# A change to a kernel

A Trainium2 kernel in raw Bass. Each change is traced through the code before it is run; then its result is given, and at the end why.

## The inputs

From the reference program:

~~~python
D_MODEL = 2048
BATCH = 1
SEQ = 256
DEPTH = 2
N_MIXERS = 2
POOL_WINDOWS = (2, 4, 8, 16)
N_POOL_GROUPS = 4
POOL_GROUP_DIM = D_MODEL // N_POOL_GROUPS
ATTN_PATTERNS = ((128, 1), (512, 4), (2048, 16))
N_ATTN_GROUPS = 3
HEAD_DIM = 128
N_SLOTS = 8
GROUP_WIDTH = N_SLOTS * HEAD_DIM
QKV_WIDTH = 3 * N_ATTN_GROUPS * GROUP_WIDTH
BLOCK = 128
N_TOTAL_HEADS = N_ATTN_GROUPS * N_SLOTS
D_FF = 4 * D_MODEL
LN_EPS = 1e-5
DEEPNORM_ALPHA = (2 * DEPTH) ** 0.25
DEEPNORM_BETA = (8 * DEPTH) ** -0.25
N_POOL_LAYERS = (DEPTH + 1) // 2
N_ATTN_LAYERS = DEPTH // 2
DEPTH_2 = 1
MIX_WIDTH = D_MODEL
SSM_WIDTH = MIX_WIDTH // 2
SSM_GROUP = 16
SSM_GROUPS = SSM_WIDTH // SSM_GROUP
SSM_STATE = 64
DT_MIN = 1e-3
DT_MAX = 1e-1
QK_NOPE_DIM = 128
QK_ROPE_DIM = 64
V_HEAD_DIM = 128
MLA_WIDTH = MIX_WIDTH - SSM_WIDTH
MLA_HEADS = MLA_WIDTH // V_HEAD_DIM
Q_LORA_RANK = D_MODEL // 4
KV_LORA_RANK = D_MODEL // 8
ROPE_THETA = 10000.0
Q_BLOCK = 128
CONV_WIDTH = 3
RMS_EPS = 1e-6
def setup_inputs(seed=0):
    out = dict(first_inputs(seed))
    for name, value in second_inputs(seed + 1).items():
        if name != "x":
            out[name + "_2"] = value
    return out
def setup_inputs(seed=0):
    import zlib
    import numpy as np
    out = dict(_drawn_inputs(seed))
    spreads = {}
    factors = {'attn_norm_w_2': 3.322,
     'ssm_lambda_re_2': 200.0,
     'ssm_lambda_im_2': 32.088,
     'ssm_log_dt_2': 35.856,
     'ssm_b_re_2': 44.576,
     'ssm_b_im_2': 45.088,
     'ssm_c_re_2': 44.448,
     'ssm_c_im_2': 44.68,
     'ssm_b_glu_2': 3.357}
    for name, (base, spread) in spreads.items():
        noise = np.random.default_rng([zlib.crc32(name.encode()), seed]).standard_normal(out[name].shape)
        drawn = base * np.exp(spread * noise) if base else spread * noise
        out[name] = __import__('jax').numpy.asarray(drawn.astype(out[name].dtype))
    for name, factor in factors.items():
        out[name] = (out[name] * factor).astype(out[name].dtype)
    return out
~~~

## The kernel

This version passes the check below. Parts that the changes do not touch are left out, as marked.

~~~python
from contextlib import ExitStack
import concourse.bass as bass
from concourse import mybir
F32 = mybir.dt.float32
F32R = mybir.dt.float32r
I32 = mybir.dt.int32
ALU = mybir.AluOpType
ACT = mybir.ActivationFunctionType
AX = mybir.AxisListType
P = 128
T = 256
D = 2048
DT = D // P
FF = 4 * D
FF2 = 5632
HID = 512
SLOTS = 4
CW = 2048
# ... lines 19 to 33 left out
SCAN_DVE = 12
STAGES = (("pool_in", 4), ("pool_group", 1), ("pool_out", 4), ("mlp0", 32), ("attn", 24), ("attn_out", 2),
          ("mlp1", 32), ("mixer", 11), ("ffn", 33))
QUAD, N_QUADS = {}, 0
for _name, _n in STAGES:
    QUAD[_name] = N_QUADS
    N_QUADS += _n
BLOCK, _b = {}, 0
for _name, _n in (("pool_in", 4), ("pool_group", 4), ("mlp0", 16), ("mlp1", 16), ("proj", 4), ("ffn", 22)):
    BLOCK[_name] = _b
    _b += _n
UNITS, _u = {}, 4
for _name, _n in (("pool_out", 4), ("mlp0", 64), ("attn_out", 4), ("mlp1", 64), ("ffn", 44)):
    UNITS[_name] = _u
    _u += 2 * _n
TAIL, _t = {}, 0
for _name, _n in (("pool_out", 1), ("mlp0", 4), ("attn_out", 2), ("mlp1", 4), ("out_mla", 2), ("ffn", 4)):
# ... lines 51 to 56 stand in the diff
            ("ffn_conv_w_2", 3 * 2 * FF2 // P), ("ffn_conv_b_2", 2 * FF2 // P))
FEAT, N_FEAT = {}, 0
for _name, _n in FEATURES:
    FEAT[_name] = N_FEAT
# ... lines 61 to 67 left out
LO0, _l = {}, 0
for _name, _n in (("mix0", 4), ("mlp0", 4), ("mix1", 4), ("attn2", 4), ("q", 1), ("kv", 1), ("mla", 2), ("ffn2", 4)):
    LO0[_name] = _l
    _l += _n
TOKEN = {c: i for i, c in enumerate([("mix0", 0), ("mix0", 1), ("mlp0", 0), ("mlp0", 1), ("mix1", 0), ("mix1", 1), ("mlp1", 0), ("attn2", 0),
                                     ("mlp1", 1), ("attn2", 1), ("ffn2", 0), ("ffn2", 1), ("final", 0), ("final", 1)])}
TURNED = {n: i for i, n in enumerate(("mix0", "mlp0", "mix1", "attn2", "ffn2"))}
GAIN = {"mix0": ("ln_mix_g", 0, "ln_mix_b", 0), "mlp0": ("ln_mlp_g", 0, "ln_mlp_b", 0), "mix1": ("ln_mix_g", DT, "ln_mix_b", DT),
# ... lines 76 to 91 left out
PLACE = {c: (QUAD["mixer"] + i // SLOTS, i % SLOTS) for i, c in enumerate(MIXER)}
# ... lines 93 to 95 left out
class Steps:
    def __init__(self, eng, sem):
        self.eng, self.sem, self.n, self.it, self.per = eng, sem, 0, None, 0
    def __call__(self, ins):
        ins.then_inc(self.sem, 1)
        self.n += 1
    def settle(self):
        if self.it is None:
            self.eng.wait_ge(self.sem, self.n)
        else:
            self.eng.wait_ge(self.sem, self.it * self.per + self.n)
# ... lines 107 to 112 left out
def build(nc, x_t, x_rows, gain_rows, weights, ssm_compact, ssm_skip, features, consts, dist_table, ssm_lam, positions, out):
    with ExitStack() as ctx:
        def sem(name):
            return ctx.enter_context(nc.semaphore(name))
# ... lines 117 to 144 left out
        whi = sb("whi", [P, SLOTS, CW], F32R)
        wlo = sb("wlo", [P, SLOTS, CW], F32R)
        resid = sb("resid", [P, 2, D])
        arena = (nc.sbuf_base + 31) // 32 * 32 + 256
        def at(name, kib, shape, dt=F32):
            return nc.alloc_sbuf_tensor_at(name, shape, dt, offset=arena + int(kib * 1024))
        x_pair = at("x_pair", 0, [P, 2, DT, T], F32R)
        xhi, xlo = x_pair[:, 0], x_pair[:, 1]
# ... lines 153 to 167 left out
        hid = at("hid", 48, [P, 4, T])
        hid_hi = at("hid_hi", 52, [P, 4, T], F32R)
        hid_lo = at("hid_lo", 56, [P, 4, T], F32R)
        last_hi = at("last_hi", 60, [P, 4, T], F32R)
        last_lo = at("last_lo", 64, [P, 4, T], F32R)
        end_hi = at("end_hi", 84, [P, 4, T], F32R)
# ... lines 174 to 179 stand in the diff
        prob_t = at("prob_t", 67.5, [P, N_GROUPS, 384])
        dist = at("dist", 73.5, [P, N_GROUPS, 384])
        b_wide = at("b_wide", 78, [P, 2, 2, STEP, 32])
        c_wide = at("c_wide", 80, [P, 2, 2, STEP + 1, 32])
# ... lines 184 to 220 left out
        ps = ctx.enter_context(nc.psum_tensor("ps", [P, 8, 512], F32))
# ... lines 222 to 225 left out
        def block_ps(b):
            return ps[:, 2 * b:2 * b + 2, :].rearrange("p b (h t) -> p (b h) t", t=T)
        def wait_used(eng, q, s=SLOTS - 1):
            eng.wait_ge(chunk_used, q * SLOTS + (SLOTS + s + 1))
        def up_quad(q0, g, per):
            return q0 if isinstance(g, int) and g == 0 else g * per + (q0 - 1)
# ... lines 232 to 235 left out
        def ccol(name, a=0, n=None, rows=P):
            n = dict(CONSTS)[name] - a if n is None else n
            return const[0:rows, CONST[name] + a:CONST[name] + a + n]
        landed = [sem(f"landed{i}") for i in range(SLOTS)]
        hi_ready, lo_ready, chunk_used = sem("hi_ready"), sem("lo_ready"), sem("chunk_used")
        x_landed = [sem(f"x_landed{i}") for i in range(4)]
        table_landed, lam_landed, out_landed = sem("table_landed"), sem("lam_landed"), sem("out_landed")
        ones_ready = sem("ones_ready")
        x_hi_ready, x_lo_ready, resid_landed, resid_ready = sem("x_hi_ready"), sem("x_lo_ready"), sem("resid_landed"), sem("resid_ready")
        tail_done, tok_var, tok_std, tok_xc, tok_turned, tok_y, x_scaled, row_used = (
            sem(n) for n in ("tail_done", "tok_var", "tok_std", "tok_xc", "tok_turned", "tok_y", "x_scaled", "row_used"))
# ... lines 247 to 252 stand in the diff
        y_hi, y_lo, powers_ready = sem("y_hi"), sem("y_lo"), sem("powers_ready")
        norm_sq, norm_var, norm_std, norm_y, norm_hi, norm_lo = (
            sem(n) for n in ("norm_sq", "norm_var", "norm_std", "norm_y", "norm_hi", "norm_lo"))
        qkv_copied, v_turned, v_ready = sem("qkv_copied"), sem("v_turned"), sem("v_ready")
        scores_done, shift_ready, exp_done, prob_ready = sem("scores_done"), sem("shift_ready"), sem("exp_done"), sem("prob_ready")
        turned, turned_copied, head_done, head_hi, head_lo = (sem(n) for n in ("turned", "turned_copied", "head_done", "head_hi", "head_lo"))
        compact_landed, skip_landed, job_ready, job_turned, job_lags, job_copied, lags_copied, inner_ready, tables_stored, inner_stored = (
            sem(n) for n in ("compact_landed", "skip_landed", "job_ready", "job_turned", "job_lags", "job_copied", "lags_copied",
                             "inner_ready", "tables_stored", "inner_stored"))
        drive_landed = [sem(f"drive_landed{i}") for i in range(3)]
        read_landed, fill_free = sem("read_landed"), sem("fill_free")
        angles_ready, trig_ready, table_ready = sem("angles_ready"), sem("trig_ready"), sem("table_ready")
        drive_done, state_copied, scan_done, scan_rest_done, y_done, y_ready = (
            sem(n) for n in ("drive_done", "state_copied", "scan_done", "scan_rest_done", "y_done", "y_ready"))
        ssm_sq, ssm_var, ssm_root, ssm_high, ssm_low, y_other = (sem(n) for n in ("ssm_sq", "ssm_var", "ssm_root", "ssm_high", "ssm_low", "y_other"))
        gelu_sq, gelu_arg, gelu_sig, gelu_ready, gelu_hi_ready, gelu_lo_ready, glu_sig, gated = (
            sem(n) for n in ("gelu_sq", "gelu_arg", "gelu_sig", "gelu_ready", "gelu_hi_ready", "gelu_lo_ready", "glu_sig", "gated"))
        m_q, m_q_copied, m_kv_copied, rope_done, rope_ready, m_score, m_shift, m_exp, m_prob, m_turned, m_pt, m_out, m_out_copied = (
            sem(n) for n in ("m_q", "m_q_copied", "m_kv_copied", "rope_done", "rope_ready", "m_score", "m_shift", "m_exp", "m_prob",
                             "m_turned", "m_pt", "m_out", "m_out_copied"))
        act_steps, dve_steps, pool_steps = sem("act_steps"), sem("dve_steps"), sem("pool_steps")
# ... lines 274 to 340 left out
        def copy_y(op, hf, n, rest):
            a, k = n // 4, n % 4
            banks, tiles = (slice(4, 6), slice(0, 4)) if hf == 0 else (slice(6, 7), slice(4, 6)) if rest else (slice(7, 8), slice(6, 8))
# ... lines 344 to 348 left out
        def _(sp):
            def load(q, s, width=CW):
                sp.wait_ge(lo_ready, q * SLOTS + (s + 1))
                sp.dma_start(raw[:, s, 0:width],
                             weights[bass.ds(q * SLOTS + s, 1), :, 0:width].rearrange("a p c -> p (a c)")).then_inc(landed[s], 16)
# ... lines 354 to 393 left out
            sp.wait_ge(norm_lo, LO0["attn2"] + 4)
# ... lines 395 to 407 left out
            sp.wait_ge(norm_lo, LO0["ffn2"] + 4)
# ... lines 409 to 418 left out
        def _(act):
            step = Steps(act, act_steps)
            def hi1(q, s, width=CW):
                act.wait_ge(landed[s], q * 16 + 16)
                act.wait_ge(chunk_used, q * SLOTS + (s + 1))
                act.activation(whi[:, s, 0:width], raw[:, s, 0:width], ACT.Copy).then_inc(hi_ready, 1)
            def hi4(q, widths=(CW,) * 4):
                for s in range(SLOTS):
                    hi1(q, s, widths[s])
# ... lines 428 to 433 left out
            def norm_squares(name, src):
                act.wait_ge(norm_lo, LO0[name])
# ... lines 436 to 440 left out
            def norm_root(name):
                k = NORM[name]
                act.wait_ge(norm_lo, LO0[name])
# ... lines 444 to 456 left out
            def x_piece(name, y, p):
                n = 4 * TURNED[name] + p + 1
                gain, g0, bias, b0 = GAIN[name]
                if LO0[name] + p >= 2:
                    act.wait_ge(norm_lo, LO0[name] + max(0, p - 1))
# ... lines 462 to 471 left out
                act.activation(xhi[:, 4 * p:4 * p + 4, :], y[:, p % 2], ACT.Copy).then_inc(norm_hi, 1)
# ... lines 473 to 491 left out
            def table_out(j, last=False):
                act.wait_ge(inner_stored, j * 16 + 16)
                load_skip(j)
                act.wait_ge(job_turned, j + 1)
                act.activation(drive_out[:].rearrange("p e r c -> p (e r c)"), ps[:, 2, :], ACT.Copy).then_inc(job_copied, 1)
                act.wait_ge(job_lags, j + 1)
                for i in range(STEP):
                    rows = slice(32 * i, 32 * i + 32)
                    ins = act.activation(lag_out[rows, :, 32 * i:P], ps[rows, 3, 0:256].rearrange("p (e c) -> p e c", e=2)[:, :, 0:P - 32 * i],
                                         ACT.Copy)
                ins.then_inc(lags_copied, 1)
                act.wait_ge(job_copied, j + 2)
                pairs = bass.ds(j * 2, 2)
                act.dma_start(drive_dram[pairs].rearrange("e p c -> p e c"), drive_out[:].rearrange("p e r c -> p e (r c)")).then_inc(tables_stored, 16)
                for r in range(2):
                    ins = act.dma_start(read_dram[pairs, :, r * P:r * P + P].rearrange("e p c -> p e c"),
                                        c_wide[:, :, r, 1:STEP + 1, :].rearrange("p e k c -> p e (k c)")).then_inc(tables_stored, 16)
                if not last:
                    load_compact(j + 1)
            def inner_store(j):
                act.wait_ge(inner_ready, j + 1)
                act.dma_start(read_dram[bass.ds(j * 2, 2), :, 2 * P:3 * P].rearrange("e p c -> p e c"), inner_out[:]).then_inc(inner_stored, 16)
            def mlp(name, tables=False):
# ... lines 515 to 525 stand in the diff
                    act.wait_ge(hidden_ready, g + (h0 + 1))
                    if not last and not (isinstance(g, int) and g == 0):
                        wait_used(act, g * 2 + q0)
                    act.activation(last_hi[:] if last else hid_hi[:], hid[:], ACT.Copy).then_inc(hidden_hi, 1)
                hi4(q0 + 1)
                activate(0)
                split(0)
# ... lines 533 to 553 stand in the diff
            act.dma_start(lam[:], ssm_lam).then_inc(lam_landed, 16)
            act.dma_start(pos_i, positions.partition_broadcast(ROPE)).then_inc(lam_landed, 16)
            act.wait_ge(lam_landed, 32)
            act.activation(par[:, 0, :], lam[:, 2, :], ACT.Exp).then_inc(trig_ready, 1)
            act.wait_ge(angles_ready, 1)
            act.activation(par[:, 1, :], par[:, 1, :], ACT.Exp).then_inc(trig_ready, 1)
            for p in range(4):
                act.wait_ge(x_landed[p], 16)
                act.activation(xhi[:, 4 * p:4 * p + 4, :], x_in[:, 4 * p:4 * p + 4, :], ACT.Copy).then_inc(x_hi_ready, 1)
# ... lines 563 to 567 left out
            hi4(0)
# ... lines 569 to 575 left out
            def copy_u(b):
                wait_used(act, b)
                act.activation(u_pad[:, bass.ds(b, 1), :, PAD:PAD + T].rearrange("p a n t -> p (a n) t"),
                               block_ps(b % 2), ACT.Copy).then_inc(block_free, 1)
# ... lines 580 to 585 left out
            def mixed_high(g):
                grp = 3 - g
                act.wait_ge(block_free, 2 + BLOCK["pool_group"] + g + 1)
                act.activation(xhi[:, 4 * grp:4 * grp + 4, :], u_pad[:, g, :, PAD:PAD + T], ACT.Copy).then_inc(y_hi, 1)
# ... lines 590 to 702 left out
            def copy_u(b):
# ... lines 704 to 709 left out
                ins.then_inc(block_free, 1)
            def copy_in(b):
                wait_used(act, *PLACE["proj", 4 * b + 3 if b < 3 else 14])
                n = 4 if b == 2 else 3
                act.activation(mix_in[:, 4 * b - 8:4 * b - 8 + n, :], block_ps(b % 2)[:, 0:n, :], ACT.Copy).then_inc(block_free, 1)
# ... lines 715 to 825 left out
            hi_mixer(34, 35)
            norm_root("mla")
            norm_high("mla", mla_hi)
            hi_mixer(35, 43)
# ... lines 830 to 841 stand in the diff
                act.wait_ge(conv_done, g * 2 + 1)
                act.activation(gate_sig[:], conv[:, 0:4, :], ACT.Sigmoid).then_inc(sig_ready, 1)
            def ffn_split(g, last=False):
                act.wait_ge(hidden_ready, g + (h0 + 1))
                if not last and not (isinstance(g, int) and g == 0):
                    wait_used(act, g * 3 + (q0 + 1))
                act.activation(end_hi[:] if last else hid_hi[:], hid[:], ACT.Copy).then_inc(hidden_hi, 1)
            def group(g, q, last=False):
                conv_first(g, 0)
                hi1(q, 0)
                gate(g)
                for s in range(1, SLOTS):
                    hi1(q, s)
                conv_first(g, 1)
                if last:
                    ffn_split(g, True)
                hi4(q + 1)
                if not last:
                    ffn_split(g)
# ... lines 861 to 869 left out
        def _(dve):
            step = Steps(dve, dve_steps)
            def lo1(q, s, width=CW):
                dve.wait_ge(hi_ready, q * SLOTS + (s + 1))
                dve.tensor_tensor(wlo[:, s, 0:width], raw[:, s, 0:width], whi[:, s, 0:width].bitcast(F32),
                                  ALU.subtract).then_inc(lo_ready, 1)
            def lo4(q, widths=(CW,) * 4):
                for s in range(SLOTS):
                    lo1(q, s, widths[s])
# ... lines 879 to 882 left out
            def norm(name, gain, src, dst_hi, dst_lo):
# ... lines 884 to 890 left out
                def lo(p):
                    dve.wait_ge(norm_hi, LO0[name] + p + 1)
                    a = slice(p * w, p * w + w)
                    dve.tensor_tensor(dst_lo[:, a, :], y[:, a, :], dst_hi[:, a, :].bitcast(F32), ALU.subtract).then_inc(norm_lo, 1)
# ... lines 895 to 902 left out
            def add_rows(nb, bank, sem_, n):
                r = rows_of(resid, nb)
                return dve.tensor_tensor(r, r, ps[:, bank:bank + 2, :], ALU.add).then_inc(sem_, n)
            def add_half(tt, nb, bank, sem_, value):
                r = row_block(resid, tt, nb)
                dve.tensor_tensor(r, r, ps[:, bank, :], ALU.add).then_inc(sem_, 1)
# ... lines 909 to 912 left out
            def add_block(nb, bank, sem_, n, value):
                add_rows(nb, bank, sem_, n)
# ... lines 915 to 940 left out
            def x_low(name, y, p):
                dve.wait_ge(norm_hi, LO0[name] + p + 1)
                a = slice(4 * p, 4 * p + 4)
                dve.tensor_tensor(xlo[:, a, :], y[:, p % 2], xhi[:, a, :].bitcast(F32), ALU.subtract).then_inc(norm_lo, 1)
            def tail(name, last, sem_, base, y, q, widths=(CW,) * 4, norm_at=0, lo_at=0, n_early=1, none=False):
                rms, n = GAIN[name][2] is None, len(last)
                for i, (nb, banks, _, done) in enumerate(last):
                    dve.wait_ge(tail_done, done)
                    add_half(0, nb, banks[0], sem_, base + i + 1)
                close_stats(0, rms)
                for i, (nb, banks, place, _) in enumerate(last):
# ... lines 952 to 957 left out
                    add_half(1, nb, banks[1], sem_, base + n + i + 1)
# ... lines 959 to 970 left out
            def mlp_tail(name):
                q = QUAD[name] + 2 * (FF // HID) - 1
                return [(nb, (4 + nb, 4 + nb), (q, nb), TAIL[name] + nb + 1) for nb in range(4)]
            def rescale_gain(name, row_name, used=None):
                for tt in range(2):
                    ins = dve.scalar_tensor_tensor(out=resid[:, tt, :], in0=resid[:, tt, :], scalar=ALPHA, in1=row[row_name][:],
                                                   op0=ALU.mult, op1=ALU.mult)
                    if used is None:
# ... lines 979 to 981 left out
            def rescale_bias(row_name):
                for tt in range(2):
                    step(dve.scalar_tensor_tensor(out=resid[:, tt, :], in0=row[row_name][:], scalar=ALPHA, in1=resid[:, tt, :],
                                                  op0=ALU.mult, op1=ALU.add))
                step.settle()
            def rescale(name):
                dve.wait_ge(rows_landed[name], 32)
# ... lines 989 to 994 stand in the diff
            def mlp(name):
                q0, h0 = QUAD[name], HIDDEN[name]
                n = FF // HID
# ... lines 998 to 1011 stand in the diff
            dve.memset(ones[:], 1.0).then_inc(ones_ready, 1)
            dve.memset(win_a[:, :, 0:PAD], 0.0)
            dve.memset(win_b[:, :, 0:PAD], 0.0)
            dve.memset(u_pad[:, :, :, 0:PAD].rearrange("p a n t -> p (a n) t"), 0.0).then_inc(pad_ready, 1)
            def op(out_, a, b_, o):
                step(dve.tensor_tensor(out_, a, b_, o))
                step.settle()
            def reduce_angle(out_, angle, tmp, quarter):
                def ts(o, a, s1, s2, o1, o2=ALU.bypass):
                    step(dve.tensor_scalar(o, a, s1, s2, o1, o2) if s2 is not None else dve.tensor_scalar(o, a, s1, None, o1))
# ... lines 1022 to 1027 left out
                ts(tmp, angle, 1.0 / two_pi, 0.25 if quarter else 0.0, ALU.mult, ALU.add)
# ... lines 1029 to 1040 left out
            dve.sem_inc(angles_ready, 1)
            op(par[:, 4, :], li, dt, ALU.mult)
            for p in range(4):
                a = slice(4 * p, 4 * p + 4)
                dve.wait_ge(x_hi_ready, p + 1)
                dve.tensor_tensor(xlo[:, a, :], x_in[:, a, :], xhi[:, a, :].bitcast(F32), ALU.subtract).then_inc(x_lo_ready, 1)
            lo4(0)
            reduce_angle(par[:, 2, :], par[:, 4, :], par[:, 5, :], False)
            dve.sem_inc(angles_ready, 1)
            reduce_angle(par[:, 3, :], par[:, 4, :], par[:, 5, :], True)
            dve.sem_inc(angles_ready, 1)
# ... lines 1052 to 1096 left out
            def mixed_out(g):
# ... lines 1098 to 1103 left out
                ins.then_inc(block_free, 1)
            def mixed_low(g):
                grp = 3 - g
                dve.wait_ge(y_hi, g + 1)
                dve.tensor_tensor(xlo[:, 4 * grp:4 * grp + 4, :], u_pad[:, g, :, PAD:PAD + T],
                                  xhi[:, 4 * grp:4 * grp + 4, :].bitcast(F32), ALU.subtract).then_inc(y_lo, 1)
# ... lines 1110 to 1119 left out
            dve.sem_inc(angles_ready, 1)
            lo1(2, 3)
            reduce_angle(rope_cos[:], rope_angle, rope_tmp, True)
            dve.sem_inc(angles_ready, 1)
# ... lines 1124 to 1141 left out
            dve.sem_inc(table_ready, 1)
# ... lines 1143 to 1207 left out
            dve.wait_ge(rows_landed["mlp0"], 16)
# ... lines 1209 to 1214 left out
            dve.wait_ge(rows_landed["mlp0"], 32)
# ... lines 1216 to 1230 left out
            def gain_rows_of(tt):
                dve.wait_ge(tok_var, TOKEN["mlp1", tt] + 1)
# ... lines 1233 to 1245 left out
            last = mlp_tail("mlp1")
            dve.wait_ge(rows_landed["mlp1"], 32)
# ... lines 1248 to 1279 left out
            def close_scan(hf):
# ... lines 1281 to 1283 left out
                dve.sem_inc(scan_done, 1)
            def rope(n, dst):
                dve.wait_ge(rope_done, n + 1)
                bank = 5 if n else 3
# ... lines 1288 to 1290 left out
                dve.tensor_tensor(dst, dst, rope_a[:], ALU.add).then_inc(rope_ready, 1)
# ... lines 1292 to 1323 left out
            def gate_y(i):
                a = slice(2 * i, 2 * i + 2)
                dve.wait_ge(glu_sig, i + 1)
                dve.sem_inc(fill_free, 1)
# ... lines 1328 to 1411 left out
            last = [(nb, (b, b + 1), PLACE["out_mla", 2 * nb + 1], TAIL["out_mla"] + nb - 1)
                    for nb, b in ((2, fill_bank("out_mla", 2)), (3, fill_bank("out_mla", 3)))]
            tail("ffn2", last, fill_free, FILL["out_mla", 2], y_rms, QUAD["ffn"], lo_at=1, none=True)
            q0, h0, n = QUAD["ffn"], HIDDEN["ffn"], FF2 // HID
            def conv_rest(g, half_):
                dve.wait_ge(conv_start, g * 2 + (half_ + 1))
                for lag, tap in ((1, 1), (2, 0)):
# ... lines 1419 to 1425 stand in the diff
                            step(ins)
# ... lines 1427 to 1442 stand in the diff
                    step.settle()
                    dve.tensor_tensor(hid[:], hid[:], conv[:, 4:8, :], ALU.mult).then_inc(hidden_ready, 1)
                def split(hi, lo):
                    dve.wait_ge(hidden_hi, g + (h0 + 1))
                    dve.tensor_tensor(lo[:], hid[:], hi[:].bitcast(F32), ALU.subtract).then_inc(hidden_lo, 1)
                if last:
                    value()
# ... lines 1450 to 1468 stand in the diff
                    dve.scalar_tensor_tensor(out=row_block(out_rows, tt, nb), in0=row_block(resid, tt, nb), scalar=row_rstd[:, tt:tt + 1],
                                             in1=row["final_g"][:, 512 * nb:512 * nb + 512], op0=ALU.mult, op1=ALU.mult).then_inc(tok_y, 1)
            q, base = q0 + 3 * n - 1, UNITS["ffn"] + 8 * (n - 1)
            for nb in range(4):
                dve.wait_ge(tail_done, TAIL["ffn"] + nb + 1)
# ... lines 1474 to 1484 left out
        def _(pool):
# ... lines 1486 to 1488 left out
            for g in range(4):
                grp = 3 - g
                w = POOL_WINDOWS[grp]
                pool.wait_ge(block_free, 2 + g + 1)
# ... lines 1493 to 1510 left out
            pool.sem_inc(inner_stored, 16)
            pool.sem_inc(tables_stored, 48)
            pool.sem_inc(job_copied, 1)
            pool.sem_inc(lags_copied, 1)
            pool.wait_ge(table_ready, 1)
            step.settle()
            with pool.Fori(0, JOBS) as j:
# ... lines 1518 to 1541 left out
                pool.sem_inc(job_ready, 1)
                pool.wait_ge(lags_copied, j + 2)
                pool.wait_ge(skip_landed, j * 16 + 16)
                pool.tensor_tensor(inner_out[:], inner_out[:], lag_out[:], ALU.add).then_inc(inner_ready, 1)
# ... lines 1546 to 1567 left out
            pool.sem_inc(powers_ready, 1)
            rest = 16 - SCAN_DVE
            for hf in range(2):
                first = 16 * hf + SCAN_DVE
# ... lines 1572 to 1577 left out
                pool.sem_inc(scan_rest_done, 1)
# ... lines 1579 to 1583 left out
        def _(pe):
            pe.sem_inc(chunk_used, SLOTS)
            pe.sem_inc(block_free, 2)
            pe.sem_inc(down_free, 4)
            pe.sem_inc(head_lo, 1)
            def chunk(q, s):
                pe.wait_ge(lo_ready, q * SLOTS + (SLOTS + s + 1))
            def three(o, w_hi, w_lo, x_hi, x_lo, first, last):
                pe.matmul(o, w_hi, x_hi, start=first, stop=False)
                pe.matmul(o, w_hi, x_lo, start=False, stop=False)
                return pe.matmul(o, w_lo, x_hi, start=False, stop=last)
            def tile(o, s, off, stride, kts, xh, xl, x_ready=None):
                for k in range(kts):
                    if x_ready is not None and k % 4 == 0:
                        pe.wait_ge(x_ready[0], x_ready[1] + k // 4 + 1)
# ... lines 1599 to 1604 stand in the diff
                for n, k in enumerate(order):
                    if x_ready is not None and n % 4 == 0:
                        pe.wait_ge(x_ready[0], x_ready[1] + n // 4 + 1)
                    c = slice(k * P, k * P + P)
                    ins = three(o, whi[:, s, c], wlo[:, s, c], xhi[:, k, :], xlo[:, k, :], n == 0, n == DT - 1)
                ins.then_inc(chunk_used, n_used)
            def quad_block(q, set_, free, x_ready=None, tiles=4, order=range(DT)):
                pe.wait_ge(block_free, free)
                for s in range(tiles):
                    last = s == tiles - 1
                    quad_tile(q, set_, s, SLOTS - 1 if last else s, 1 + SLOTS - tiles if last else 1, x_ready if s == 0 else None, order)
# ... lines 1616 to 1632 left out
            def turn_x(name, src, sem_, value, n_free):
                for tt in range(2):
                    for nb in range(4):
# ... lines 1636 to 1638 left out
                        for i in range(4):
                            c = slice(512 * nb + i * P, 512 * nb + i * P + P)
                            ins = pe.transpose(block_ps(TURNED_IN[name][nb])[:, i, tt * P:tt * P + P], src[:, tt, c], ccol("ident"))
                        if tt == 1:
                            ins.then_inc(tok_turned, 1)
            def pair_first(name, o, s0, s1, done):
                for p in range(4):
                    pe.wait_ge(norm_lo, LO0[name] + p + 1)
                    for s in (s0, s1):
                        if p == 0:
                            done(s)
                        for k in range(4 * p, 4 * p + 4):
                            c = slice(k * P, k * P + P)
                            ins = three(o[s], whi[:, s, c], wlo[:, s, c], xhi[:, k, :], xlo[:, k, :], k == 0, k == DT - 1)
                        if p == 3 and s == s0:
                            ins.then_inc(chunk_used, 1)
            def block_first(name, q, free):
                pe.wait_ge(block_free, free)
                b = TURNED_IN[name][0]
# ... lines 1658 to 1666 stand in the diff
                        ins = rows_tile(down_ps(s)[:, tt, :], s, tt, range(4), hid_hi, hid_lo, True, True)
                    ins.then_inc(chunk_used, 1)
            def down_last(q, u, hidden, hi, lo, tables=False):
                pe.wait_ge(hidden_lo, hidden)
                for tt in range(2):
                    if tt and tables:
                        ssm_tables(JOBS - 1)
                    for s in range(SLOTS):
                        if tt == 0:
                            chunk(q, s)
# ... lines 1677 to 1680 left out
                        rows_tile(ps[:, 4 + s, :], s, tt, range(4), hi, lo, True, True).then_inc(chunk_used if tt else tail_done, 1)
            def ssm_tables(j):
                pe.wait_ge(job_ready, j + 1)
                pe.wait_ge(job_copied, j + 1)
# ... lines 1685 to 1688 left out
                pe.wait_ge(lags_copied, j + 1)
                for e in range(2):
                    for r in range(2):
                        ins = pe.matmul(ps[:, 3, e * P:e * P + P], b_four[:, e, r].rearrange("p k c -> p (k c)"),
# ... lines 1693 to 1711 stand in the diff
                    pe.wait_ge(job_copied, JOBS + 1)
                    pe.wait_ge(lags_copied, JOBS + 1)
            pe.wait_ge(ones_ready, 1)
            for b in range(4):
                quad_block(b, b % 2, b + 1, (x_lo_ready, 0) if b == 0 else None)
            for g in range(4):
                b = BLOCK["pool_group"] + g
                pe.wait_ge(pooled_lo, g + 1)
                pe.wait_ge(block_free, b + 1)
                chunk(QUAD["pool_group"], g)
                for nt in range(4):
                    ins = tile(block_ps(b % 2)[:, nt, :], g, nt * P, 512, 4, pool_hi[:, g % 2], pool_lo[:, g % 2])
                ins.then_inc(chunk_used, 1)
            q, u = QUAD["pool_out"], UNITS["pool_out"]
            def pool_rows(n, tt, s):
                return rows_tile(down_ps(n)[:, tt, :], s, tt, range(12 - 4 * s, 16 - 4 * s), xhi, xlo, s == 0, s == 3)
            for nb in range(3):
                pe.wait_ge(down_free, u + 2 * nb - 2)
                for s in range(SLOTS):
# ... lines 1731 to 1734 left out
                    pool_rows(nb, 1, s).then_inc(chunk_used, 1)
# ... lines 1736 to 1740 left out
            for s in range(SLOTS):
                pool_rows(3, 1, s).then_inc(chunk_used, 1)
            pe.wait_ge(block_free, 2 + BLOCK["mlp0"])
# ... lines 1744 to 1747 left out
            def qkv(h, odd, g, part):
# ... lines 1749 to 1756 left out
                tile(half(b + part // 2, part % 2), part, 0, P, DT, xhi, xlo).then_inc(chunk_used, 1 if part < 2 else 2)
            def qkv_first():
                q = QUAD["attn"]
                pair_first("mlp0", [half(0, 0), None, half(1, 0)], 0, 2, lambda s: chunk(q, s if s < 2 else 3))
                tile(half(0, 1), 1, 0, P, DT, xhi, xlo).then_inc(chunk_used, 3)
# ... lines 1762 to 1779 left out
            def mix(h, odd):
# ... lines 1781 to 1823 left out
            head_rows(0, 1, 0, low).then_inc(chunk_used, 1)
# ... lines 1825 to 1827 left out
            head_rows(1, 1, 1, low).then_inc(chunk_used, 1)
# ... lines 1829 to 1837 left out
            head_rows(0, 1, 2, high[3:4], 3).then_inc(chunk_used, 1)
            chunk(q, 3)
            head_rows(1, 0, 3, high)
            head_rows(1, 1, 3, high).then_inc(chunk_used, 1)
            for tt in range(2):
                for s in range(SLOTS):
# ... lines 1844 to 1846 left out
                    if tt:
                        ins.then_inc(chunk_used, 1)
# ... lines 1849 to 1854 left out
            def drive(b):
                pe.wait_ge(block_free, 2 + n0 + b // 2 + 1)
# ... lines 1857 to 1878 left out
            def rope(src, bank=5):
                pe.matmul(ps[0:ROPE, bank, 0:T], ccol("sel"), src, start=True, stop=True)
                pe.matmul(ps[0:ROPE, bank, T:2 * T], ccol("rot"), src, start=True, stop=True).then_inc(rope_done, 1)
            def proj_tile(i):
                if i % 4 == 0:
                    pe.wait_ge(block_free, n0 + i // 4 + 1)
# ... lines 1885 to 1910 left out
            def project_kv(h):
# ... lines 1912 to 1920 left out
                ins.then_inc(chunk_used, 1)
# ... lines 1922 to 1945 left out
            def fill_glu(i, j):
# ... lines 1947 to 1956 left out
                if j:
                    ins.then_inc(chunk_used, 1)
# ... lines 1959 to 1962 left out
            def out_ready(kind, i):
# ... lines 1964 to 1969 left out
                elif i < 2:
                    pe.wait_ge(norm_lo, LO0["mla"] + i + 1)
            def out_fill(kind, i, tt):
# ... lines 1973 to 1975 left out
                if tt:
                    ins.then_inc(chunk_used, 1)
# ... lines 1978 to 1989 left out
            pe.wait_ge(norm_lo, LO0["kv"] + 1)
# ... lines 1991 to 2029 left out
            for tt in range(2):
                for i in range(4, 8):
                    if tt == 0:
                        out_ready("out_mla", i)
                    ins = out_rows_tile("out_mla", i, tt)
                    if tt:
                        ins.then_inc(chunk_used, 2 if i == 7 else 1)
                    elif i % 2:
# ... lines 2038 to 2048 stand in the diff
            down_last(q0 + 3 * n - 1, UNITS["ffn"] + 8 * (n - 1), h0 + n, end_hi, end_lo)
def shape_constants():
    import numpy as np
    t = np.zeros((P, N_CONST), np.float32)
# ... lines 2053 to 2057 left out
    lag = np.arange(T)[:, None] - np.arange(T)[None, :]
    for g, (window, dil) in enumerate(((128, 1), (512, 4), (2048, 16))):
        ok = (lag >= 0) & (lag <= window) & (lag % dil == 0)
        d = np.where(ok, lag, far)
        dist[:, 384 * g:384 * g + 128] = d[:P, :P]
        dist[:, 384 * g + 128:384 * g + 384] = d[P:, :]
    c = np.where(lag >= 0, 0.0, -far)
# ... lines 2065 to 2081 left out
def pack_weights(i):
# ... lines 2083 to 2094 left out
    def ffn(up, down):
# ... lines 2096 to 2163 left out
~~~

## The check

Each version is built for the chip and then run in the instruction-level simulator with its race detector on. The run must end, and the outputs must be finite and agree with the reference within bounds. A version can fail by a data race, a semaphore race, a deadlock, NaN or inf, wrong values, a read of memory that it has not written, or a refusal by the build. The simulator fills memory that was never written with NaN and refuses most reads of bytes that still belong to an earlier tile. The race detector takes semaphore waits and drains, with what follows from them, as order. Queue order serves between TensorE's matmuls and transposes, except in the row-tile case below; on another engine it does not order a compute instruction's write after an earlier compute instruction's read, whatever the distance. It also counts as data races, when nothing orders them, two engines on one PSUM bank and 32-partition quadrant, reads included; two matmuls from different row tiles of one tiling mode into one bank and quadrant; and two Pool instructions in which different Q7 cores both read or both write the same 16 partitions, the cores being counted from each operand's start partition. A wait on an engine's compute instruction covers its earlier compute instructions. Most reads of SBUF or PSUM bytes last written under another tensor's name are refused, padding included.

## Change 1, to the kernel above

~~~diff
--- before.py
+++ after.py
@@ -51,6 +51,9 @@
     TAIL[_name] = _t
     _t += _n
 HIDDEN = {"mlp0": 0, "mlp1": FF // HID, "ffn": 2 * FF // HID}
+WIDE = {"mlp0": 0, "mlp1": FF // P, "ffn": 2 * FF // P}
+FIRST_BANKS = {"mix0": (2, 0, 3, 1), "mix1": (2, 0, 3, 1), "ffn2": (0, 2, 1, 3)}
+FIRST_ORDER = (0, 2, 1, 3)
 FEATURES = (("pool_scale", DT), ("ln_mix_g", 2 * DT), ("ln_mix_b", 2 * DT), ("ln_mlp_g", 2 * DT), ("ln_mlp_b", 2 * DT),
             ("attn_norm_w_2", DT), ("ffn_norm_w_2", DT), ("ssm_d_2", 8), ("ssm_b_glu_2", 8),
             ("mla_q_norm_w_2", 4), ("mla_kv_norm_w_2", 2), ("ssm_out_norm_w_2", 8), ("mla_out_norm_w_2", 8),
@@ -174,6 +177,7 @@
         end_lo = at("end_lo", 88, [P, 4, T], F32R)
         conv = at("conv", 60, [P, 8, T])
         gate_sig = at("gate_sig", 68, [P, 4, T])
+        up_sum = at("up_sum", 32, [P, 2, 4, T])
         qkv_t = at("qkv_t", 48, [P, N_GROUPS, 3, T])
         v_rows = at("v_rows", 57, [P, 2, N_GROUPS, 2, HD])
         score = at("score", 63, [P, N_GROUPS, 384])
@@ -247,6 +251,7 @@
         rows_landed = {n: sem("rows_landed_" + n) for n in ("mix0", "mlp0", "mix1", "mlp1", "final")}
         block_free = sem("block_free")
         down_free = sem("down_free")
+        tile_summed = sem("tile_summed")
         hidden_ready, hidden_hi, hidden_lo = sem("hidden_ready"), sem("hidden_hi"), sem("hidden_lo")
         conv_start, conv_done, sig_ready = sem("conv_start"), sem("conv_done"), sem("sig_ready")
         pad_ready, summed, pooled, pooled_hi, pooled_lo = (sem(n) for n in ("pad_ready", "summed", "pooled", "pooled_hi", "pooled_lo"))
@@ -515,11 +520,8 @@
                 q0, b0, h0 = QUAD[name], BLOCK[name], HIDDEN[name]
                 n = FF // HID
                 def activate(g):
-                    wait_used(act, up_quad(q0, g, 2))
-                    if not (isinstance(g, int) and g + h0 == 0):
-                        act.wait_ge(hidden_lo, g + h0)
-                    first = isinstance(g, int) and g == 0
-                    act.activation(hid[:], block_ps(1 if first else 0), ACT.Relu).then_inc(block_free, 1)
+                    act.wait_ge(tile_summed, g * 4 + (WIDE[name] + 4))
+                    act.activation(hid[:], hid[:], ACT.Relu).then_inc(block_free, 1)
                     act.wait_ge(block_free, g + (b0 + 3))
                     act.activation(hid[:], hid[:], ACT.Square).then_inc(hidden_ready, 1)
                 def split(g, last=False):
@@ -533,21 +535,22 @@
                 with act.Fori(0, n - 2) as g:
                     hi4(g * 2 + (q0 + 2))
                     activate(g + 1)
-                    if tables:
-                        table_out(g)
-                    hi4(g * 2 + (q0 + 3))
+                    for s in range(SLOTS):
+                        if tables and s == 2:
+                            table_out(g)
+                        hi1(g * 2 + (q0 + 3), s)
                     split(g + 1)
                     if tables:
                         inner_store(g)
                 hi4(q0 + 2 * n - 2)
                 activate(n - 1)
-                if tables:
-                    table_out(n - 2)
                 split(n - 1, True)
+                for s in range(SLOTS):
+                    if tables and s == 2:
+                        table_out(n - 2)
+                    hi1(q0 + 2 * n - 1, s)
                 if tables:
                     inner_store(n - 2)
-                hi4(q0 + 2 * n - 1)
-                if tables:
                     row_sqrt(name, 0, "ln_eps")
                     table_out(n - 1, True)
                     inner_store(n - 1)
@@ -830,12 +833,12 @@
             tail("ffn2", "rms_eps", y_rms, QUAD["ffn"], none=True)
             q0, b0, h0, n = QUAD["ffn"], BLOCK["ffn"], HIDDEN["ffn"], FF2 // HID
             def conv_first(g, half_):
-                wait_used(act, up_quad(q0, g, 3) + half_)
+                act.wait_ge(tile_summed, g * 8 + (WIDE["ffn"] + 4 * half_ + 4))
                 if not (isinstance(g, int) and g == 0):
                     act.wait_ge(hidden_ready, g + h0)
                 for nt in range(4):
                     i = g * 4 + (half_ * (FF2 // P) + nt)
-                    ins = act.activation(conv[:, 4 * half_ + nt, :], block_ps(half_)[:, nt, :], ACT.Identity,
+                    ins = act.activation(conv[:, 4 * half_ + nt, :], up_sum[:, half_, nt, :], ACT.Identity,
                                          scale=fcol("ffn_conv_w_2", i + 2 * (2 * FF2 // P)), bias=fcol("ffn_conv_b_2", i))
                 ins.then_inc(conv_start, 1)
             def gate(g):
@@ -989,6 +992,23 @@
                 rescale_gain(name, name + "_g")
                 step.settle()
                 rescale_bias(name + "_b")
+            def sum_tile(out_, q, s, bank):
+                wait_used(dve, q, s)
+                dve.tensor_reduce(out_[:, s, :], ps[:, bank, :].rearrange("p (h t) -> p t h", h=2), axis=AX.X, op=ALU.add).then_inc(tile_summed, 1)
+            def lo4_first(name, out_, q):
+                banks = FIRST_BANKS[name]
+                sum_tile(out_, q, 0, banks[0])
+                lo1(q + 1, 0)
+                sum_tile(out_, q, 2, banks[2])
+                sum_tile(out_, q, 1, banks[1])
+                lo1(q + 1, 1)
+                lo1(q + 1, 2)
+                sum_tile(out_, q, 3, banks[3])
+                lo1(q + 1, 3)
+            def lo4_sum(q, out_, q_up):
+                for s in range(SLOTS):
+                    sum_tile(out_, q_up, s, s)
+                    lo1(q, s)
             def add_down(q, nb):
                 wait_used(dve, q, nb)
                 add_rows(nb, 4 + 2 * (nb % 2), down_free, 2)
@@ -998,14 +1018,16 @@
                 def split(g, hi=hid_hi, lo=hid_lo):
                     dve.wait_ge(hidden_hi, g + (h0 + 1))
                     dve.tensor_tensor(lo[:], hid[:], hi[:].bitcast(F32), ALU.subtract).then_inc(hidden_lo, 1)
-                lo4(q0 + 1)
+                lo4_first("mix" + name[-1], hid, q0)
                 rescale("mix" + name[-1])
                 split(0)
                 with dve.Fori(0, n - 2) as g:
-                    lo4(g * 2 + (q0 + 2))
+                    dve.wait_ge(hidden_lo, g + (h0 + 1))
+                    lo4_sum(g * 2 + (q0 + 2), hid, g * 2 + (q0 + 1))
                     lo4_add(g * 2 + (q0 + 3), g * 2 + (q0 + 2))
                     split(g + 1)
-                lo4(q0 + 2 * n - 2)
+                dve.wait_ge(hidden_lo, h0 + n - 1)
+                lo4_sum(q0 + 2 * n - 2, hid, q0 + 2 * n - 3)
                 split(n - 1, last_hi, last_lo)
                 lo4_add(q0 + 2 * n - 1, q0 + 2 * n - 2)
             dve.sem_inc(lo_ready, SLOTS)
@@ -1419,7 +1441,7 @@
                     for nt in range(4):
                         i = g * 4 + (half_ * (FF2 // P) + nt)
                         o = conv[:, 4 * half_ + nt, lag:T]
-                        ins = dve.scalar_tensor_tensor(out=o, in0=block_ps(half_)[:, nt, 0:T - lag],
+                        ins = dve.scalar_tensor_tensor(out=o, in0=up_sum[:, half_, nt, 0:T - lag],
                                                        scalar=fcol("ffn_conv_w_2", i + tap * (2 * FF2 // P)), in1=o,
                                                        op0=ALU.mult, op1=ALU.add)
                         if lag == 1:
@@ -1427,16 +1449,19 @@
                     if lag == 1:
                         step.settle()
                 ins.then_inc(conv_done, 1)
-                dve.wait_ge(conv_done, g * 2 + (half_ + 1))
-                dve.sem_inc(block_free, 1)
-            def group(g, q, adds, last=False):
+            def group(g, q, q_up, adds, last=False):
+                gate_sum, value_sum = up_sum[:, 0], up_sum[:, 1]
                 conv_rest(g, 0)
+                if not (isinstance(g, int) and g == 0):
+                    dve.wait_ge(conv_done, g * 2)
+                sum_tile(value_sum, q_up, 0, 0)
                 lo1(q, 0)
                 dve.wait_ge(sig_ready, g + 1)
                 if not (isinstance(g, int) and g == 0):
                     dve.wait_ge(hidden_lo, g + h0)
                 step(dve.tensor_tensor(hid[:], conv[:, 0:4, :], gate_sig[:], ALU.mult))
                 for s in range(1, SLOTS):
+                    sum_tile(value_sum, q_up, s, s)
                     lo1(q, s)
                 conv_rest(g, 1)
                 def value():
@@ -1450,19 +1475,24 @@
                 for s in range(SLOTS):
                     if adds:
                         add_down(q, s)
+                    else:
+                        if s == 0:
+                            dve.wait_ge(conv_done, g * 2 + 1)
+                        sum_tile(gate_sum, q, s, s)
                     lo1(q + 1, s)
                     if s == 0:
                         split(end_hi, end_lo) if last else value()
                 if not last:
                     split(hid_hi, hid_lo)
-            lo4(q0 + 1)
-            group(0, q0 + 2, False)
+            lo4_first("ffn2", up_sum[:, 0], q0)
+            group(0, q0 + 2, q0 + 1, False)
             with dve.Fori(0, n - 2) as g:
                 step.enter(g, 9)
-                group(g + 1, g * 3 + (q0 + 4), True)
-                lo4(g * 3 + (q0 + 6))
+                group(g + 1, g * 3 + (q0 + 4), g * 3 + (q0 + 3), True)
+                dve.wait_ge(conv_done, g * 2 + 3)
+                lo4_sum(g * 3 + (q0 + 6), up_sum[:, 0], g * 3 + (q0 + 5))
                 step.leave(n - 2)
-            group(n - 1, q0 + 3 * n - 2, True, True)
+            group(n - 1, q0 + 3 * n - 2, q0 + 3 * n - 3, True, True)
             def finish_rows(tt):
                 open_rstd("final", tt)
                 for nb in range(4):
@@ -1599,6 +1629,41 @@
                     c = slice(off + k * stride, off + k * stride + P)
                     ins = three(o, whi[:, s, c], wlo[:, s, c], xh[:, k, :], xl[:, k, :], k == 0, k == kts - 1)
                 return ins
+            def wide(o, w_hi, w_lo, k, first, last):
+                if first:
+                    pe.matmul(o, w_hi, x_pair[:, :, k, :], start=True, stop=False)
+                    pe.matmul(o[:, 0:T], w_lo, xhi[:, k, :], start=False, stop=False)
+                    return None
+                pe.matmul(o[:, 0:T], w_lo, xhi[:, k, :], start=False, stop=False)
+                return pe.matmul(o, w_hi, x_pair[:, :, k, :], start=False, stop=last)
+            def wide_tile(q, s, bank, n_used):
+                chunk(q, s)
+                for k in range(DT):
+                    c = slice(k * P, k * P + P)
+                    ins = wide(ps[:, bank, :], whi[:, s, c], wlo[:, s, c], k, k == 0, k == DT - 1)
+                ins.then_inc(chunk_used, n_used)
+            def wide_block(q, summed_, tables=None):
+                for s in range(4):
+                    pe.wait_ge(tile_summed, summed_ + s)
+                    if tables is not None and s == 2:
+                        pe.wait_ge(job_copied, tables)
+                        pe.wait_ge(lags_copied, tables)
+                    wide_tile(q, s, s, 1)
+            def wide_first(name, q, free):
+                pe.wait_ge(block_free, free)
+                banks = FIRST_BANKS[name]
+                for p in range(4):
+                    pe.wait_ge(norm_lo, LO0[name] + p + 1)
+                    for s in (0, 2):
+                        if p == 0:
+                            chunk(q, s)
+                        for k in range(4 * p, 4 * p + 4):
+                            c = slice(k * P, k * P + P)
+                            ins = wide(ps[:, banks[s], :], whi[:, s, c], wlo[:, s, c], k, k == 0, k == DT - 1)
+                        if p == 3 and s == 0:
+                            ins.then_inc(chunk_used, 1)
+                wide_tile(q, 1, banks[1], 2)
+                wide_tile(q, 3, banks[3], 1)
             def quad_tile(q, set_, s, slot, n_used, x_ready=None, order=range(DT)):
                 chunk(q, slot)
                 o = block_ps(set_)[:, s, :]
@@ -1658,9 +1723,11 @@
                 pair_first(name, [block_ps(b)[:, s, :] for s in range(4)], 0, 2, lambda s: chunk(q, s))
                 quad_tile(q, b, 1, 1, 2)
                 quad_tile(q, b, 3, 3, 1)
-            def down(q, u, hidden):
+            def down(q, u, hidden, between=None):
                 pe.wait_ge(hidden_lo, hidden)
                 for s in range(SLOTS):
+                    if s == 2 and between is not None:
+                        between()
                     chunk(q, s)
                     pe.wait_ge(down_free, u + (2 * s - 2))
                     for tt in range(2):
@@ -1693,19 +1760,23 @@
                                         c_wide[:, e, r, 0:STEP, :].rearrange("p k c -> p (k c)"), start=r == 0, stop=r == 1)
                 ins.then_inc(job_lags, 1)
             def mlp(name, tables=False):
-                q0, b0, h0, n = QUAD[name], BLOCK[name], HIDDEN[name], FF // HID
+                q0, b0, h0, n, w0 = QUAD[name], BLOCK[name], HIDDEN[name], FF // HID, WIDE[name]
                 def rest(g):
-                    if tables:
-                        pe.wait_ge(block_free, g + (b0 + 3))
+                    def job():
+                        pe.wait_ge(tile_summed, g * 4 + (w0 + 8))
                         ssm_tables(g)
-                    down(g * 2 + (q0 + 2), g * 8 + UNITS[name], g + (h0 + 1))
-                block_first("mix" + name[-1], q0, b0 + 2)
-                quad_block(q0 + 1, 0, b0 + 2)
+                    down(g * 2 + (q0 + 2), g * 8 + UNITS[name], g + (h0 + 1), job if tables else None)
+                wide_first("mix" + name[-1], q0, b0 + 2)
+                pe.wait_ge(tile_summed, w0 + 3)
+                wide_tile(q0 + 1, 0, 0, 1)
+                pe.wait_ge(tile_summed, w0 + 4)
+                for s in range(1, 4):
+                    wide_tile(q0 + 1, s, s, 1)
                 if tables:
                     pe.wait_ge(table_landed, 48)
                 with pe.Fori(0, n - 2) as g:
                     rest(g)
-                    quad_block(g * 2 + (q0 + 3), 0, g + (b0 + 4))
+                    wide_block(g * 2 + (q0 + 3), g * 4 + (w0 + 5), g + 2 if tables else None)
                 rest(n - 2)
                 down_last(q0 + 2 * n - 1, UNITS[name] + 8 * (n - 1), h0 + n, last_hi, last_lo, tables)
                 if tables:
@@ -2038,11 +2109,12 @@
                         ins.then_inc(tail_done, 1)
             turn_x("ffn2", xn, fill_free, FILL["out_mla", 2] + 4, 1)
             q0, b0, h0, n = QUAD["ffn"], BLOCK["ffn"], HIDDEN["ffn"], FF2 // HID
+            w0 = WIDE["ffn"]
             def up(g, quad):
                 for i in range(2):
-                    quad_block(quad + i, i, g * 2 + (b0 + i + 1))
-            block_first("ffn2", q0, b0 + 1)
-            quad_block(q0 + 1, 1, b0 + 2)
+                    wide_block(quad + i, g * 8 + (w0 + 4 * i - 3))
+            wide_first("ffn2", q0, b0 + 1)
+            wide_block(q0 + 1, w0 + 1)
             with pe.Fori(0, n - 1) as g:
                 up(g + 1, g * 3 + (q0 + 2))
                 down(g * 3 + (q0 + 4), g * 8 + UNITS["ffn"], g + (h0 + 1))
~~~

### Trace

1. Hunks in order.
- Tables: WIDE gives `tile_summed` bases 0, 64, 128. FIRST_BANKS maps first-quad tiles to banks. FIRST_ORDER has no printed use.
- `up_sum`: F32 [P,2,4,256], 8 KiB at arena 32..40. New semaphore `tile_summed`.
- ACT mlp: `activate` waits `tile_summed` and applies Relu in place on `hid`. `table_out` moves between slots 1 and 2, and at the end `split` precedes the last hi1 loop.
- ACT ffn: `conv_first` reads `up_sum` instead of PSUM.
- DVE helpers: `sum_tile`, `lo4_first`, `lo4_sum`.
- DVE mlp: sums go into `hid`, with `hidden_lo` waits.
- DVE ffn: `conv_rest` reads `up_sum`; its trailing `conv_done` wait and `block_free` increment are removed. `group` gains sums and `conv_done` waits.
- PE: `wide`, `wide_tile`, `wide_block`, `wide_first`; `down` gains `between`; mlp and ffn waits move to `tile_summed`.

2. Is the arithmetic of `wide` complete? For k=0 the pair matmul has start=True and fills all 512 columns, then w_lo·xhi is added to columns 0..255. For later k the pair comes last, so `last` carries the increment. Halves hold w_hi·xhi + w_lo·xhi and w_hi·xlo. The reduce over `h` gives exactly what `three` accumulated. One tile fills one bank, so each start clears only its own tile's bits; the Trainium skill's PSUM page makes the cleared region the bank by the quadrants written. A 512-column moving operand is within the limit of the skill's TensorE page. DVE reads a single PSUM input in the reduce, which is legal.

3. First-quad banks, mlp: tiles 0,1,2,3 go to banks 2,0,3,1. Increments on `chunk_used`: +1 after tile 0, +2 after tile 1 (covering tile 2), +1 after tile 3. DVE sums in the order 0,2,1,3 with thresholds +1,+3,+2,+4, all consistent. PE then writes bank 0 after `tile_summed` w0+3 (tile 1, the third sum, was bank 0) and banks 1..3 after w0+4. For ffn the map is 0,2,1,3: sums release banks 0,1,2,3 in that order, matching `wide_block(q0+1, w0+1)` waiting w0+1..w0+4. Bank reuse closes.

4. mlp loop, g=0. DVE waits `hidden_lo` h0+1, which follows `hidden_hi`, so both readers of `hid` have finished before `sum_tile(hid, q0+1, ...)`. ACT waits `g * 4 + (WIDE[name] + 4)` with g=1, i.e. w0+8, after all four sums. PE's next block waits w0+5..w0+8 for banks 0..3. In the middle, g=7, `activate(8)` waits w0+36 = 9 groups of 4. Last: `activate(15)` waits w0+64, the total. mlp1 starts at 64, and ffn at 128, so bases agree.

5. Could the moved `table_out` deadlock? ACT issues hi1 for slots 0,1 of the next quad, which need down slots 0,1. PE runs those, then `job()` waits `tile_summed` g*4+w0+8, met by `lo4_sum` before `lo4_add`. `ssm_tables(g)` fills banks 2,3; ACT copies them; PE continues with slot 2, whose `down_free` needs only the add of nb 0. `wide_block` waits job_copied and lags_copied g+2 before bank 2, and the seed increments make that "job g copied". At the end, `table_out(n - 2)` needs `inner_stored` from `inner_store(n - 3)` in the loop. No cycle appears.

6. ffn counts: 8 sums a group. `conv_first(g,0)` waits g*8+w0+4 and `conv_first(g,1)` g*8+w0+8. For g=0 these are the gate sums from `lo4_first` and the value sums in `group`. `up(g+1)` waits from g*8+w0+5 (block 0: value banks of group g summed) and g*8+w0+9 (gate banks of group g+1). Consistent. Who owned arena 32..40 earlier is in left-out lines; the printed lines cannot settle that, or where `final_g` lands.

7. Overwrites of `up_sum`. Value half: `dve.wait_ge(conv_done, g * 2)` before the first sum covers `conv_rest(g-1, 1)`. Gate half: `conv_done` ≥ 2g+3 for group g+1, or 1 for group 0, covers `conv_rest(·, 0)`. ACT's reads are covered because `conv_rest` waited on `conv_start`. These close.

8. The removed pair was `dve.wait_ge(conv_done, g * 2 + (half_ + 1))` and `dve.sem_inc(block_free, 1)`. The increment has no remaining printed ffn consumer. Which later DVE read depended on the wait? For half 0, `conv[:, 0:4, :]` is read after `dve.wait_ge(sig_ready, g + 1)`; ACT raised that after waiting `conv_done` g*2+1, so it is covered.

9. For half 1, `value()` runs `step.settle()` and then `dve.tensor_tensor(hid[:], hid[:], conv[:, 4:8, :], ALU.mult)`. Does `settle` cover the lag-2 writes of `conv[:, 4:8, 2:T]`? `step(ins)` sits under `if lag == 1:`, and `step.enter(g, 9)` confirms the count: 4 + 1 + 4 steps a group. The four lag-2 instructions increment no `dve_steps`; only the last of them increments `conv_done`. So `settle` stops at the lag-1 writes and the gate multiply.

10. Does any other wait intervene? Last group: `value()` is called directly after `conv_rest(g, 1)`, with only `settle` between. Middle groups: `add_down(q, 0)` waits `chunk_used` (PE), and `lo1(q + 1, 0)` waits `hi_ready`; ACT's hi1 of that quad waits `landed` and `chunk_used`, and between `conv_first(g,1)` and it there is no `conv_done` wait for the second half. Group 0: `dve.wait_ge(conv_done, g * 2 + 1)` asks for 1, already met by half 0, where 2 is needed. The ordering wait, 2g+2, comes only in the next group's `group`, after `value()`.

11. Is queue order enough on VectorE? The skill's VectorE page says the pipeline drain does not make a same-engine read-after-write safe, and calls for a semaphore. The detector counts waits and drains as order, with queue order serving TensorE only. Hence the lag-2 write and the `value()` read of `conv[:, 4:8]` are unordered in every ffn group, beginning with group 0.

12. Weighing: bank reuse, semaphore counts and the moved table job hold. The one certain fault is the dropped `conv_done` wait before `value()`, independent of schedule; the arena at 32..40 remains unseen and is only possible. Forecast: a data race on `conv` between two VectorE instructions, first met in ffn group 0.

Verdict before the run: it fails with a data race (chance of passing: 6 in 100).

### Result

The version failed with a data race.

~~~text
RaceCondition: Single-core race (core 0)
READ(conv_78) without proper synchronization with prior op WRITE(conv_78) which is DVE instruction #1413, but this READ is only synchronized with DVE instructions through #1412.
Prior Instruction I-4338 : DVE TensorScalarPtr wait:S[dve_steps]>=400 out=[dt.float32@conv_78_set+1026:[[2048, 128], [1, 254]]] in=[dt.float32@up_sum_80_set+1024:[[2048, 128], [1, 254]], dt.float32@feat_set+258:[[566, 128], [1, 1]], dt.float32@conv_78_set+1026:[[2048, 128], [1, 254]]] op0=AluOpType.mult reverse0=False op1=AluOpType.add reverse1=False apply_transpose=False is_tensor_scalar_addr=False is_scalar_tensor_tensor=True is_tensor_tensor_scan=False negate_second_output=False 
Current Instruction I-4348 : DVE TensorTensor wait:S[dve_steps]>=400 out=[dt.float32@hid_71_set:[[1024, 128], [1, 1024]]] in=[dt.float32@hid_71_set:[[1024, 128], [1, 1024]], dt.float32@conv_78_set+1024:[[2048, 128], [1, 1024]]] op=AluOpType.mult  update:S[hidden_ready]++1
~~~

## Trying a fix

Steps 8 to 10 found this: DVE instruction #1413 (I-4338) is the lag-2 write at `conv` offset 1026, I-4348 the `value()` multiply. Both wait only for `dve_steps` 400, which covers DVE through #1412. `value()` needs `conv_done` at `g * 2 + 2`; one wait there serves every group.

~~~diff
--- before.py
+++ after.py
@@ -1466,4 +1466,5 @@
                 conv_rest(g, 1)
                 def value():
+                    dve.wait_ge(conv_done, g * 2 + 2)
                     step.settle()
                     dve.tensor_tensor(hid[:], hid[:], conv[:, 4:8, :], ALU.mult).then_inc(hidden_ready, 1)
~~~

The last lag-2 instruction of half 1 raises `conv_done` to 2g+2, and a wait on it covers the three before it, so the multiply is ordered after all four writes. The increment precedes the wait in the same queue and depends on nothing later, so no deadlock follows; no count changes. The remaining risk is a fault further on, in the ffn loop or where arena 32..40 meets other tensors in left-out lines. Chance of passing: 80 in 100.

The patched version passed the check.

The pass confirms the cause and the cure for the check: the wait on the last lag-2 write holds back `value()` and nothing needless before it (the patched version was not run on a chip). No part of the change is given up; `add_down(q, 0)` and `lo1(q + 1, 0)` still come before the wait in the middle groups. It makes `dve.wait_ge(conv_done, g * 2)` in the next group redundant.

## Why change 1 failed

The check's rules decide: between compute instructions queue order serves only TensorE, and a wait on an engine's compute instruction covers its earlier compute instructions. The deleted `dve.wait_ge(conv_done, g * 2 + (half_ + 1))` protected this read in the passing kernel.

The stale reads measured on the page that step 11 names vanish with one intervening DVE op. The reported pair has several between, but in the last group `value()` follows the fourth lag-2 write with none between. No version was run on a chip, so harm there is unclear.

The trace in hindsight. The forecast was right, and steps 8 to 10 decided it. The "exactly" of step 2 holds for the terms alone: the sum is grouped differently, so its rounding may differ. Step 6 left the earlier owner of arena 32..40 to left-out lines; the patched version keeps `up_sum` there and passed, which settles that doubt for the check. The bank, `tile_summed` and table-job reasoning of steps 3 to 6 is untouched by the repair, and the version that rests on it passed, though no run tested those hunks alone.

To carry over. When a change deletes a wait, list every later access that the wait ordered, those of its own engine included, and check which instructions the remaining waits, such as `settle`, really cover.
